# A change to a kernel

A Trainium2 kernel in raw Bass. Each change is traced through the code before it is run; then its result is given, and at the end why.

## The inputs

From the reference program:

~~~python
D_MODEL = 1024
BATCH = 1
SEQ = 256
DEPTH = 1
GRID_W = 64
CTX_LEN = 256
NH_M = 4
DQK_M = D_MODEL // 8
DV_M = D_MODEL // 4
MLSTM_CHUNK = 128
NH_D = 8
DH_D = D_MODEL // 16
Q_BLOCK = 128
ROPE_BASE = 10000.0
N_EXPERTS = 32
TOP_K = 4
D_FF = D_MODEL
SWIGLU_LIMIT = 7.0
SWIGLU_ALPHA = 1.702
EXPERT_BLOCK = 128
NORM_EPS = 1e-6
SPLIT_SIZES = (NH_M * DQK_M, NH_M * DQK_M, NH_M * DV_M, 4 * NH_M, NH_M * DV_M,
               NH_D * 2 * DH_D, NH_D * 2 * DH_D, NH_D * 2 * DH_D, D_MODEL, D_MODEL)
IN_COLS = sum(SPLIT_SIZES)
DEPTH_2 = 2
N_META = 16
BLOCK = 128
PAD = BLOCK - N_META
D_RNN = D_MODEL
LRU_BLOCKS = 8
LRU_BS = D_RNN // LRU_BLOCKS
LRU_C = 8.0
CONV_A = 4
N_Q_HEADS = 16
N_KV_HEADS = 2
HEAD_DIM = 64
Q_PER_KV = N_Q_HEADS // N_KV_HEADS
WINDOW = 128
Q_DIM = N_Q_HEADS * HEAD_DIM
KV_DIM = N_KV_HEADS * HEAD_DIM
EVEN_IN = 2 * D_RNN + Q_DIM + 2 * KV_DIM
EVEN_MIX = D_RNN + Q_DIM
D_SSM = 2 * D_MODEL
SSD_HEADDIM = 64
SSD_HEADS = D_SSM // SSD_HEADDIM
def setup_inputs(seed=0):
    out = dict(first_inputs(seed))
    for name, value in second_inputs(seed + 1).items():
        if name != "x":
            out[name + "_2"] = value
    return out
def setup_inputs(seed=0):
    import zlib
    import numpy as np
    out = dict(_drawn_inputs(seed))
    spreads = {}
    factors = {'mlstm_norm_g': 15.088,
     'diff_norm_g': 9.536,
     'router_b': 3.156,
     'exp_b1': 8.0,
     'exp_b2': 37.553,
     'l0_lru_b_a_2': 40.372,
     'l0_lru_b_x_2': 8.0,
     'l0_ffn_conv_b_2': 5.439,
     'l1_ssm_conv_b_2': 7.747,
     'l1_ffn_conv_b_2': 8.0,
     'norm2_g': 2.673}
    for name, (base, spread) in spreads.items():
        noise = np.random.default_rng([zlib.crc32(name.encode()), seed]).standard_normal(out[name].shape)
        drawn = base * np.exp(spread * noise) if base else spread * noise
        out[name] = jnp.asarray(drawn.astype(out[name].dtype))
    for name, factor in factors.items():
        out[name] = (out[name] * factor).astype(out[name].dtype)
    return out
~~~

## The kernel

This version passes the check below. Parts that the changes do not touch are left out, as marked.

~~~python
import math
from contextlib import ExitStack
import concourse.bass as bass
from concourse import mybir
import numpy as np
F32 = mybir.dt.float32
I32 = mybir.dt.int32
U32 = mybir.dt.uint32
ALU = mybir.AluOpType
ACT = mybir.ActivationFunctionType
AX_X = mybir.AxisListType.X
P = 128
D = 1024
KT = D // P
T = 256
TT = T // P
EPS = 1e-6
NH_M, DV_M = 4, 256
NH_D, DH_D = 8, 64
LAM_INIT = 0.8 - 0.6 * math.exp(-0.3 * 0)
GRID_W, ROPE_BASE = 64, 10000.0
NE, TOPK, FF = 32, 4, 1024
# ... lines 23 to 33 left out
ITEMS, STARTS = [], []
# ... lines 35 to 55 left out
ROW_BANKS = (2, 3, 6)
META = 16
L = META + T
HEADS2, HD = 16, 64
# ... lines 60 to 62 left out
DS = 2 * D
ST = DS // P
SH, SG = 32, 8
CT = 32
LRU_C = 8.0
TOK = [(0, 128), (128, 128), (256, 16)]
SEG = [0, 272, 416]
STRIP = 432
R = 6
UW = 2048
NL = 2
def layout(items):
    at, out = 0, {}
# ... lines 76 to 79 left out
PARAM, NPARAM = layout([
# ... lines 81 to 83 left out
    ("lru_lam", 8), ("sinks", HEADS2), ("f0_pre", 8), ("f0_post", 8), ("f0_cw", 3 * 44), ("f0_cb", 44),
    ("l1_pre", 8), ("l1_post", 8), ("ssm_cw", 4 * CT), ("ssm_cb", CT), ("dt_bias", 1), ("a_log", 1),
    ("d_skip", ST), ("gnorm", ST), ("f1_pre", 8), ("f1_post", 8), ("f1_cw", 3 * 44), ("f1_cb", 44)])
# ... lines 87 to 93 stand in the diff
    def put(name, value):
        at, n = CONST[name]
        out[:, at:at + n] = np.asarray(value, np.float32).reshape(-1, n)
# ... lines 97 to 128 left out
    pen = np.full((P, 3, L), PEN_OFF)
    for i, (t0, n) in enumerate(TOK):
# ... lines 131 to 135 left out
        pen[:n, i] = np.where(band, -dist, np.where(meta, -np.minimum(dist, P), PEN_OFF))
    put("pen", np.concatenate([pen[:, i, :t0 + n] for i, (t0, n) in enumerate(TOK)], axis=1))
    strip = np.zeros((P, STRIP))
# ... lines 139 to 144 stand in the diff
    a = np.asarray(a, np.float32).reshape(-1, P)
# ... lines 146 to 148 left out
    def put(name, value):
        at, n = PARAM[name]
        out[:, at:at + n] = np.asarray(value).reshape(-1, n)
# ... lines 152 to 191 left out
    kt = k // P // parts
# ... lines 193 to 198 left out
def lay_out(i):
# ... lines 200 to 227 left out
    for n in (0, 1):
        out[f"w_up{n}"] = units(interleave(i[f"l{n}_ffn_w_up_2"]))
# ... lines 230 to 236 stand in the diff
        self.eng, self.sem, self.n = eng, sem, 0
# ... lines 238 to 243 left out
        self.eng, self.sem, self.i, self.per, self.n = eng, sem, i, per, 0
# ... lines 245 to 253 left out
def program(nc, dram, out):
    with ExitStack() as ctx:
        def sb(name, shape, dt=F32):
            return ctx.enter_context(nc.sbuf_tensor(name, shape, dt))
        sems = {}
        def sem(name):
            if name not in sems:
                sems[name] = ctx.enter_context(nc.semaphore(name))
            return sems[name]
# ... lines 263 to 268 left out
        small = sb("small", [P, 512])
        bank = ctx.enter_context(nc.psum_tensor("bank", [P, 8, 512], F32))
# ... lines 271 to 273 left out
        def take(*shape, at=None):
            n = int(np.prod(shape))
            a = Place.at if at is None else at
            if at is None:
                Place.at += n
            Place.top = max(Place.top, a + n)
            assert a + n <= ARENA, (a + n, ARENA)
            v = arena[:, a:a + n]
            if len(shape) == 2:
                v = v.rearrange("p (a b) -> p a b", a=shape[0])
            if len(shape) == 3:
                v = v.rearrange("p (a b c) -> p a b c", a=shape[0], b=shape[1])
            return v
        def prm(name, a=0, n=1):
            at = PARAM[name][0] + a
            return par[:, at:at + n]
        def cst(name, a=0, n=None):
            at, size = CONST[name]
            return con[:, at + a:at + a + (size if n is None else n)]
        ident, ones = cst("ident"), cst("ones")
        stream = []
        for name, first, last in (("w_ada", 0, KT), ("w_proj", 0, 24), ("w_ada", KT, 3 * KT), ("w_merge", 0, 16),
                                  ("w_out", 0, 4)):
# ... lines 297 to 344 left out
        def tile_out(eng, at, last_in_unit):
            if last_in_unit:
                at.unit += 1
                eng.wait_ge(sem("unit_used"), at.unit)
            else:
                at.tile += 1
                eng.wait_ge(sem("tile_done"), at.tile)
            b = at.out % NL
            at.out += 1
            return bank[:, 6 + b, :], sem(f"bank_read{b}")
        def tile_skip(at, last_in_unit):
            if last_in_unit:
                at.unit += 1
            else:
                at.tile += 1
            at.out += 1
        def project(pe, at, n_units, rhs, n):
            for _ in range(n_units):
                s = slot_filled(pe, at)
                for c in range(2):
                    o = out_bank(pe, at)
                    for k in range(KT):
                        mm = pe.matmul(o[:, 0:n], ring[:, s, k * 256 + c * P:k * 256 + (c + 1) * P], rhs(k),
                                       start=(k == 0), stop=(k == KT - 1))
                    mm.then_inc(sem("tile_done") if c == 0 else sem("unit_used"), 1)
                at.unit += 1
        def project_tokens(pe, at, n_units, lhs, tiles):
            for _ in range(n_units):
                s = slot_filled(pe, at)
                for t in range(tiles):
                    o = out_bank(pe, at)
                    for k in range(KT):
                        mm = pe.matmul(o[:, 0:256], lhs(k, t), ring[:, s, k * 256:(k + 1) * 256],
# ... lines 378 to 393 stand in the diff
                act.activation(dst(k), src(k), ACT.Square).then_inc(sem("squares"), 1)
        def norm_sums(pe, at, sq, n, tiles=KT):
            for k in range(tiles):
                pe.wait_ge(sem("squares"), at.norm + k + 1)
# ... lines 398 to 400 left out
        def norm_root(act, at, dst, n, width):
            at.norm += 1
            act.wait_ge(sem("norm_sum"), at.norm)
            act.activation(dst, bank[:, NB_NORM, 0:n], ACT.Sqrt, bias=cst("eps"), scale=1.0 / width)\
               .then_inc(sem("norm_root"), 1)
        def norm_inverse(dve, at, chain, rs):
            at.norm += 1
            dve.wait_ge(sem("norm_root"), at.norm)
            chain(dve.reciprocal(rs, rs))
        def phase(eng, n):
            eng.drain().then_inc(sem("phase"), 1)
            eng.wait_ge(sem("phase"), 4 * n)
# ... lines 413 to 435 left out
        mrow = take(2, 2 * T)
# ... lines 437 to 446 left out
        gt1 = sb("gt1", [P, 4, 16])
# ... lines 448 to 479 left out
        Place.at = 30720
# ... lines 481 to 504 left out
        Place.at = 0
# ... lines 506 to 509 left out
        second = Place.at
# ... lines 511 to 524 left out
        Place.at = second
# ... lines 526 to 529 left out
        Place.at = second
        zs = take(ST, L)
        xb = take(CT, L)
        xt = take(3, DS)
        dtr = take(L)
        csr = take(L)
        dt1 = take(L)
# ... lines 537 to 549 stand in the diff
        ssk = sb("ssk", [P, 2, 3])
        lru1 = sb("lru1", [P, KT])
        lru2 = sb("lru2", [P, KT])
        lru3 = sb("lru3", [P, KT])
        nlru = sb("nlru", [P, KT])
        dtc = sb("dtc", [P, 3, SH])
        csc = sb("csc", [P, 3, SH])
        acl = sb("acl", [P, 2])
        wg = sb("wg", [P, KT, 16])
        wr = sb("wr", [P, KT, NE])
        wdt = sb("wdt", [P, KT, SH])
        block = ctx.enter_context(nc.Block())
        @block.sync
        def _(sp):
# ... lines 564 to 579 left out
                    sp.wait_ge(sem("phase"), 4 * 4)
# ... lines 581 to 608 left out
            sp.wait_ge(sem("phase"), 4 * LAST_PHASE)
# ... lines 610 to 612 left out
        def _(act):
# ... lines 614 to 626 left out
            for k in range(KT):
                act.activation(sq.rearrange("p a (b c) -> p (a b) c", c=512)[:, k, 0:T], xT[:, k, :], ACT.Square)
                act.activation(sq.rearrange("p a (b c) -> p (a b) c", c=512)[:, k, T:2 * T], ctxT[:, k, :],
                               ACT.Square).then_inc(sem("squares"), 1)
# ... lines 631 to 633 left out
            act.activation(ada[:, 0, :], bank[:, 6, :], ACT.Copy).then_inc(sem("ada_copied"), 1)
# ... lines 635 to 640 left out
            def copy_tiles(n_units, dst, width, func=ACT.Copy):
                for n in range(2 * n_units):
                    o, free = tile_out(act, at, n % 2 == 1)
                    act.activation(dst(n), o[:, 0:width], func).then_inc(free, 1)
            def copy_tokens(n_units, dst):
                for n in range(n_units):
                    for t in range(4):
                        o, free = tile_out(act, at, t == 3)
# ... lines 649 to 668 stand in the diff
                act.wait_ge(sem("arg_ready"), i + 1)
# ... lines 670 to 672 left out
                act.activation(emt[:, i % 2, :], bank[:, 2 + i % 2, T:2 * T], ACT.Exp).then_inc(sem("decay_ready"), 1)
            decay(0)
            for i in range(8):
# ... lines 676 to 678 left out
                act.activation(dabs, bank[:, 5, 0:T], ACT.Abs).then_inc(sem("dabs_ready"), 1)
            at.unit += 2 * KT
            phase(act, 1)
            act.activation(ada[:, :, :], bank[:, 6:8, :], ACT.Copy).then_inc(sem("ada_copied"), 1)
            norm_squares(act, lambda k: aout[:, k, :], lambda k: sq8[:, k, :])
            act.wait_ge(sem("head_sums"), 1)
            act.activation(rs8[:, 0:4, :], bank[:, 0:2, :].rearrange("p a (b c) -> p (a b) c", c=T), ACT.Sqrt,
                           bias=cst("eps"), scale=1.0 / DV_M).then_inc(sem("head_root"), 1)
            phase(act, 2)
            act.wait_ge(sem("lambda_step"), 2)
            act.activation(lamc[:, 2:4], bank[:, 4, 0:2], ACT.Exp).then_inc(sem("lambda_step"), 1)
# ... lines 690 to 712 left out
                           bias=cst("eps"), scale=1.0 / (2 * DH_D)).then_inc(sem("head_root"), 1)
# ... lines 714 to 832 left out
            def result_tiles(parts):
                for k in range(KT):
                    for _ in range(parts - 1):
                        at.unit += 1
                    o, free = tile_out(act, at, True)
                    act.activation(sqb[:, k, :], o[:, 0:L], ACT.Square).then_inc(sem("squares"), 1)
                    act.activation(ym[:, k, :], o[:, 0:L], ACT.Copy).then_inc(free, 1)
                norm_root(act, at, rsb, L, D)
            def ffn():
                pre_norm()
                for j in range(FT):
                    if j >= 2:
                        act.wait_ge(sem("ffn_conv"), at.ffn + j - 1)
                    for c in range(2):
                        o, free = tile_out(act, at, c == 1)
                        act.activation(up[:, j % 2, c, 2:], o[:, 0:L], ACT.Copy).then_inc(free, 1)
                    if j >= 1:
                        ffn_gelu(j - 1)
                ffn_gelu(FT - 1)
                at.ffn += FT
# ... lines 853 to 888 left out
            def swa_out(i):
# ... lines 890 to 895 left out
                if i % 2 == 1:
                    act.wait_ge(sem("swa_pv"), i + 1)
                    act.activation(mix[:, 8 + i // 2, :], bank[:, 7, 0:L], ACT.Copy).then_inc(sem("swa_result"), 1)
            for i in range(HEADS2):
                if i == 8:
                    act.wait_ge(sem("lru_ratio"), 8)
                    act.activation(th[:, :, :], th[:, :, :], ACT.Sqrt, scale=2.0).then_inc(sem("lru_root"), 1)
                act.wait_ge(sem("swa_negmax"), i + 1)
                b = i % 2
                for t, (t0, n) in enumerate(TOK):
                    s = sc[0:n, i % 3, SC[t]:SC[t] + t0 + n]
                    act.activation(s, s, ACT.Exp, bias=snm[0:n, b, t:t + 1],
                                   scale=HD ** -0.5, accum_out=sden[0:n, b, t:t + 1])
                act.activation(ssk[:, b, :], snm[:, b, :], ACT.Exp, bias=prm("sinks", i)).then_inc(sem("swa_exp"), 1)
# ... lines 910 to 915 left out
            ffn()
            result_tiles(2)
# ... lines 918 to 926 stand in the diff
            for n in range(CT):
                o, free = tile_out(act, at, n % 2 == 1)
                if n >= 4:
                    act.wait_ge(sem("ssm_conv"), n - 3)
                act.activation(xp[:, n % 4, 3:], o[:, 0:L], ACT.Copy).then_inc(free, 1)
                if n >= 2:
# ... lines 933 to 974 stand in the diff
            chain = Chain(dve, sem("dve_chain"))
# ... lines 976 to 978 left out
            def modulation(g, b):
# ... lines 980 to 982 left out
                bias = prm("ada_b", 16 * g, 16).rearrange("p (q c) -> p q c", q=4)
# ... lines 984 to 991 left out
            for k in range(KT):
                dve.scalar_tensor_tensor(out=u[:, k, lat], in0=xT[:, k, :], scalar=A1[:, 0, k:k + 1],
# ... lines 994 to 1011 stand in the diff
                    seg = slice(a0, a0 + T) if d == 0 else slice(a0 + T - 1, a0 - 1 if a0 else None, -1)
# ... lines 1013 to 1018 left out
            for d in range(2):
                for part in (1, 0):
                    a0 = part * T
                    seg = slice(a0, a0 + T) if d == 0 else slice(a0 + T - 1, a0 - 1 if a0 else None, -1)
                    prev = (2 * T - 1) if d == 0 else T
                    chain(dve.tensor_tensor_scan(out=mrow[0:4, d, seg], data0=arow[0:4, d, seg],
                                                 data1=arow[0:4, d, seg],
                                                 initial=0.0 if part else mrow[0:4, d, prev:prev + 1],
# ... lines 1027 to 1033 stand in the diff
                for c in range(4):
# ... lines 1035 to 1048 left out
            def divide(i):
# ... lines 1050 to 1056 left out
                ins.then_inc(sem("m_fin"), 1)
# ... lines 1058 to 1064 stand in the diff
                    decay_args(i + 1)
# ... lines 1066 to 1165 left out
            dve.tensor_scalar(perm[0:2 * NE, :], cst("ranks")[0:2 * NE, :], rank[0:2 * NE, :], None, ALU.is_equal)\
# ... lines 1167 to 1173 left out
            chain(dve.tensor_tensor(over[0:1, :], bank[0:1, 7, 2 * NE:3 * NE], cst("caps")[0:1, :], ALU.subtract))
# ... lines 1175 to 1251 left out
                dve.tensor_scalar(over[:, :], cst("caps"), -2.0 * GROUP, None, ALU.add).then_inc(sem("more_start"), 1)
# ... lines 1253 to 1304 left out
            def post_norm(g):
                norm_inverse(dve, at, chain, rsb)
                for k in range(KT):
                    ins = dve.scalar_tensor_tensor(out=ym[:, k, :], in0=ym[:, k, :], scalar=prm(g, k), in1=rsb,
                                                   op0=ALU.mult, op1=ALU.mult)
                chain(ins)
                chain(dve.tensor_tensor(hT[:, :, :], hT[:, :, :], ym[:, :, :], ALU.add))
            def conv(dst, src, w, b, taps, last):
                chain(dve.tensor_scalar(dst, src[:, 0:L], w(0), b, ALU.mult, ALU.add))
                for k in range(1, taps):
                    ins = dve.scalar_tensor_tensor(out=dst, in0=src[:, k:k + L], scalar=w(k), in1=dst,
                                                   op0=ALU.mult, op1=ALU.add)
                    if k < taps - 1 or last is None:
                        chain(ins)
                    else:
                        ins.then_inc(last, 1)
# ... lines 1321 to 1365 left out
                    ins = dve.scalar_tensor_tensor(out=sc[0:n, i % 3, a:a + w], in0=cst("pen", a, w)[0:n, :],
                                                   scalar=cst("slope", i, 1)[0:n, :],
                                                   in1=bank[0:n, 2 * (i % 3) + part, 0:w], op0=ALU.mult, op1=ALU.add)
# ... lines 1369 to 1413 left out
            post_norm("f0_post")
            phase(dve, 13)
# ... lines 1416 to 1430 stand in the diff
            dve.wait_ge(sem("dt_step"), 3)
            log1p(dve, chain, dt1[0:SH, :], dt2[0:SH, :], dt3[0:SH, :])
            chain(dve.scalar_tensor_tensor(out=dtr[0:SH, :], in0=dtr[0:SH, :], scalar=0.0, in1=dt1[0:SH, :],
                                           op0=ALU.max, op1=ALU.add))
            chain(dve.tensor_scalar(dt1[0:SH, :], dtr[0:SH, :], acl[0:SH, 0:1], -1.0, ALU.mult, ALU.mult))
# ... lines 1436 to 1502 stand in the diff
                phase(pool, n)
            pool.dma_start(b1r[0:NE, :], dram["b1rows"]).then_inc(sem("b1_loaded"), 16)
# ... lines 1505 to 1511 stand in the diff
            at = Count()
# ... lines 1513 to 1540 left out
            for t in range(4):
# ... lines 1542 to 1566 stand in the diff
            pe.wait_ge(sem("bank_read1"), at.out // 2)
# ... lines 1568 to 1605 left out
                pe.wait_ge(sem("squares"), at.norm + k + 1)
# ... lines 1607 to 1645 left out
                pe.wait_ge(sem("squares"), at.norm + k + 1)
# ... lines 1647 to 1866 left out
            def post_norm():
                norm_sums(pe, at, lambda k: sqb[:, k, :], L)
            def ffn():
                pre_norm()
                project(pe, at, FT, ub_k, L)
                at.ffn += FT
                pe.wait_ge(sem("ffn_act"), at.ffn)
                project_deep(pe, at, 2, FT // 2, lambda k: actF[:, k, :], L)
                post_norm()
# ... lines 1876 to 1920 left out
            for i in range(HEADS2):
# ... lines 1922 to 1926 left out
                for c, (s0, m) in enumerate(TOK):
                    for t in range(c, 3):
                        t0, n = TOK[t]
# ... lines 1930 to 1939 left out
            ffn()
# ... lines 1941 to 2006 stand in the diff
    chain(dve.tensor_tensor(s, s, e, ALU.mult))
# ... lines 2008 to 2010 left out
        chain(dve.scalar_tensor_tensor(out=q, in0=q, scalar=1.0 / n, in1=e, op0=ALU.add, op1=ALU.mult))
    chain(dve.scalar_tensor_tensor(out=q, in0=q, scalar=1.0, in1=s, op0=ALU.add, op1=ALU.mult))
# ... lines 2013 to 2025 left out
~~~

## The check

Each version is built for the chip and then run in the instruction-level simulator with its race detector on. The run must end, and the outputs must be finite and agree with the reference within bounds. A version can fail by a data race, a semaphore race, a deadlock, NaN or inf, wrong values, a read of memory that it has not written, or a refusal by the build. The simulator fills memory that was never written with NaN and refuses most reads of bytes that still belong to an earlier tile.

## Change 1, to the kernel above

~~~diff
--- before.py
+++ after.py
@@ -87,7 +87,7 @@
 CONST, NCONST = layout([
     ("ident", P), ("ones", P), ("before", P), ("perm", P), ("mask", 2 * 512), ("cos", T), ("sin", T),
     ("slot", GROUP * max(CAPACITY)), ("iota", 2 * NE), ("tie", NE), ("tie_col", 1), ("half", 1), ("expert", 1),
-    ("ranks", 2 * NE), ("caps", NE), ("slope", HEADS2), ("pen", 3 * P + L), ("causal", STRIP), ("eps", 1)])
+    ("ranks", 2 * NE), ("caps", NE), ("slope", HEADS2), ("pen", 3 * P + L), ("causal", STRIP), ("gsel", 2 * SG - 1), ("eps", 1)])
 PEN_OFF = -1.0e30
 def constants():
     out = np.zeros((P, NCONST), np.float32)
@@ -139,6 +139,7 @@
     for i, (t0, n) in enumerate(TOK):
         strip[:, SEG[i]:SEG[i] + L - t0] = (p + t0) <= np.arange(t0, L)[None, :]
     put("causal", strip)
+    put("gsel", np.arange(2 * SG - 1)[None, :] == SG - 1)
     put("eps", np.full((P, 1), EPS))
     return out
 def columns(a):
@@ -230,7 +231,8 @@
         out[f"w_down{n}"] = deep_units(i[f"l{n}_ffn_w_down_2"], 2)
     return {name: np.ascontiguousarray(a) for name, a in out.items()}
 ARENA = 31744
-LAST_PHASE = 20
+LAST_PHASE = 17
+DECAYS = 6
 MERGE0 = (48, 40, 64)
 class Chain:
     def __init__(self, eng, sem):
@@ -378,16 +380,20 @@
                                        start=(k == 0), stop=(k == KT - 1))
                     mm.then_inc(sem("tile_done") if t < tiles - 1 else sem("unit_used"), 1)
                 at.unit += 1
-        def project_deep(pe, at, parts, kt, rhs, n, outs=KT):
-            for _ in range(outs):
+        def project_deep(pe, at, parts, kt, rhs, n, outs=KT, first=None):
+            for out in range(outs):
                 o = out_bank(pe, at)
                 for part in range(parts):
                     s = slot_filled(pe, at)
                     for k in range(kt):
+                        if out == 0 and first is not None:
+                            first(part * kt + k)
                         mm = pe.matmul(o[:, 0:n], ring[:, s, k * P:(k + 1) * P], rhs(part * kt + k),
                                        start=(part == 0 and k == 0), stop=(part == parts - 1 and k == kt - 1))
                     mm.then_inc(sem("unit_used"), 1)
                     at.unit += 1
+        def x_turns(u):
+            return (2 * u - 2, 2 * u - 1) if 1 <= u <= 6 else ()
         NB_NORM = 5
         def norm_squares(act, src, dst, tiles=KT):
             for k in range(tiles):
@@ -537,13 +543,15 @@
         dt2 = take(L)
         dt3 = take(L)
         strips = Place.at
-        cbm = take(2, STRIP)
-        dec = take(2, STRIP)
-        wts = take(2, STRIP)
+        cbm = take(2, SEG[2])
+        dec = take(DECAYS, SEG[2])
+        dec3 = take(SH, META)
+        cbm3 = take(SG, META)
         xp = take(4, L + 3, at=strips)
         xv = take(4, L, at=strips + 4 * (L + 3))
-        sq16 = take(ST, L, at=second + ST * L)
-        rs16 = take(SG, L, at=second + 2 * ST * L)
+        assert strips + 4 * (2 * L + 3) <= strips + (2 + DECAYS) * SEG[2]
+        diag = small[:, :].rearrange("p (h t) -> p h t", h=SH)
+        rs8g = dt1
         smx = sb("smx", [P, 2, 3])
         snm = sb("snm", [P, 2, 3])
         sden = sb("sden", [P, 2, 3])
@@ -649,20 +657,20 @@
                         act.activation(dst[:, t, n * 256:(n + 1) * 256], o[:, 0:256], ACT.Copy).then_inc(free, 1)
             copy_tiles(2, lambda n: qm[:, n, :], T)
             copy_tiles(2, lambda n: km[:, n, :], 2 * T)
-            act.wait_ge(sem("gates_biased"), 1)
+            act.wait_ge(sem("gate_step"), 2)
             chain(act.activation(gt1[:, :, :], gtok[:, :, :], ACT.Abs))
-            act.activation(gt1[:, :, :], gt1[:, :, :], ACT.Exp, scale=-1.0).then_inc(sem("gate_exp"), 1)
+            act.activation(gt1[:, :, :], gt1[:, :, :], ACT.Exp, scale=-1.0).then_inc(sem("gate_step"), 1)
             copy_tokens(4, vm)
-            act.wait_ge(sem("gates_turned"), 1)
+            act.wait_ge(sem("gate_step"), 5)
             for d in range(2):
                 for kind in range(2):
                     ins = act.activation(grow[0:4, d, kind, :], bank[0:4, 2 * d + kind, :], ACT.Copy)
-            ins.then_inc(sem("grow_ready"), 1)
+            ins.then_inc(sem("gate_step"), 1)
             copy_tiles(4, lambda n: og[:, n, :], T, ACT.Sigmoid)
             copy_tiles(4, lambda n: qd[:, n, :], T)
-            act.wait_ge(sem("acol_turned"), 1)
+            act.wait_ge(sem("gate_step"), 8)
             act.activation(acol[:, :, :, :], bank[:, 4, 0:32].rearrange("p (a b c) -> p a b c", a=2, b=4),
-                           ACT.Copy).then_inc(sem("acol_ready"), 1)
+                           ACT.Copy).then_inc(sem("gate_step"), 1)
             copy_tiles(4, lambda n: kd[:, n, :], 2 * T)
             copy_tokens(4, vd)
             def decay(i):
@@ -918,9 +926,20 @@
             phase(act, 13)
             phase(act, 14)
             pre_norm()
+            act.wait_ge(sem("dt_step"), 2)
+            act.activation(acl[0:SH, 0:1], prm("a_log")[0:SH, :], ACT.Exp)
+            chain(act.activation(dt1[0:SH, :], dtr[0:SH, :], ACT.Abs))
+            act.activation(dt1[0:SH, :], dt1[0:SH, :], ACT.Exp, scale=-1.0).then_inc(sem("dt_step"), 1)
             for n in range(ST):
                 o, free = tile_out(act, at, n % 2 == 1)
                 act.activation(zs[:, n, :], o[:, 0:L], ACT.Silu).then_inc(free, 1)
+            act.wait_ge(sem("dt_step"), 6)
+            for c, (t0, n) in enumerate(TOK):
+                act.activation(csc[0:n, c, :], bank[0:n, 2, c * 64:c * 64 + SH], ACT.Copy, scale=-1.0)
+                ins = act.activation(dtc[0:n, c, :], bank[0:n, 2, c * 64 + SH:c * 64 + 2 * SH], ACT.Copy)
+            ins.then_inc(sem("dt_step"), 1)
+            act.wait_ge(sem("dt_step"), 8)
+            act.activation(dec3[0:META, :, :], dec3[0:META, :, :], ACT.Exp).then_inc(sem("dt_step"), 1)
             def conv_silu(n):
                 act.wait_ge(sem("ssm_conv"), n + 1)
                 act.activation(xb[:, n, :], xv[:, n % 4, :], ACT.Silu).then_inc(sem("ssm_silu"), 1)
@@ -933,42 +952,31 @@
                     conv_silu(n - 2)
             conv_silu(CT - 2)
             conv_silu(CT - 1)
-            act.wait_ge(sem("dt_step"), 2)
-            act.activation(acl[0:SH, 0:1], prm("a_log")[0:SH, :], ACT.Exp)
-            chain(act.activation(dt1[0:SH, :], dtr[0:SH, :], ACT.Abs))
-            act.activation(dt1[0:SH, :], dt1[0:SH, :], ACT.Exp, scale=-1.0).then_inc(sem("dt_step"), 1)
             phase(act, 15)
-            for b in range(8):
-                t = b // 4
-                act.wait_ge(sem("x_turned"), b + 1)
-                act.activation(xt[:, t, (b % 4) * 512:(b % 4 + 1) * 512], bank[:, b % 2, :], ACT.Copy)\
-                   .then_inc(sem("x_turn_read"), 1)
-            for b in range(8, 12):
-                act.wait_ge(sem("x_turned"), b + 1)
-                act.activation(xt[0:META, 2, (b % 4) * 512:(b % 4 + 1) * 512], bank[0:META, b % 2, :], ACT.Copy)\
-                   .then_inc(sem("x_turn_read"), 1)
-            act.wait_ge(sem("dt_turned"), 1)
-            for c, (t0, n) in enumerate(TOK):
-                act.activation(csc[0:n, c, :], bank[0:n, 2, c * 64:c * 64 + SH], ACT.Copy, scale=-1.0)
-                act.activation(dtc[0:n, c, :], bank[0:n, 2, c * 64 + SH:c * 64 + 2 * SH], ACT.Copy)
+            def ssm_square(n):
+                act.wait_ge(sem("ssm_gated"), n + 1)
+                act.activation(xb[:, n, :], zs[:, n, :], ACT.Square).then_inc(sem("squares"), 1)
+            for h in range(SH):
+                act.wait_ge(sem("ssm_rows"), h + 1)
+                if h >= DECAYS:
+                    act.wait_ge(sem("ssm_y"), (h - DECAYS) // 2 + 1)
+                for c, (t0, n) in enumerate(TOK[0:2]):
+                    seg = slice(SEG[c], SEG[c] + L - t0)
+                    ins = act.activation(dec[:, h % DECAYS, seg], bank[:, ROW_BANKS[h % 3], seg], ACT.Exp,
+                                         bias=csc[:, c, h:h + 1])
+                ins.then_inc(sem("ssm_decay"), 1)
+                if h % 2 == 1 and h >= 7:
+                    ssm_square((h - 7) // 2)
+            for n in range(ST - 3, ST):
+                ssm_square(n)
+            act.wait_ge(sem("group_step"), 1)
+            act.activation(rs8g[0:SG, :], bank[0:SG, 1, 0:L], ACT.Sqrt, bias=cst("eps")[0:SG, :], scale=1.0 / (DS // SG))\
+               .then_inc(sem("group_step"), 1)
+            result_tiles(1)
             phase(act, 16)
-            for h in range(SH):
-                act.wait_ge(sem("ssm_args"), h + 1)
-                act.activation(dec[:, h % 2, 0:SEG[2]], dec[:, h % 2, 0:SEG[2]], ACT.Exp)
-                act.activation(dec[0:META, h % 2, SEG[2]:], dec[0:META, h % 2, SEG[2]:], ACT.Exp)\
-                   .then_inc(sem("ssm_decay"), 1)
-            phase(act, 17)
-            norm_squares(act, lambda k: zs[:, k, :], lambda k: sq16[:, k, :], ST)
-            for g in range(SG):
-                act.wait_ge(sem("group_sums"), g + 1)
-                act.activation(rs16[:, g, :], bank[:, g, 0:L], ACT.Sqrt, bias=cst("eps"), scale=1.0 / (DS // SG))\
-                   .then_inc(sem("group_root"), 1)
-            phase(act, 18)
-            result_tiles(1)
-            phase(act, 19)
             ffn()
             result_tiles(2)
-            phase(act, 20)
+            phase(act, 17)
         @block.vector
         def _(dve):
             at = Count()
@@ -994,18 +1002,18 @@
                                          in1=rs[:, lat], op0=ALU.mult, op1=ALU.mult)
                 dve.scalar_tensor_tensor(out=u[:, k, T:2 * T], in0=ctxT[:, k, :], scalar=A1[:, 1, k:k + 1],
                                          in1=rs[:, T:2 * T], op0=ALU.mult, op1=ALU.mult).then_inc(sem("u_scaled"), 1)
-            dve.wait_ge(sem("gates_done"), 1)
+            dve.wait_ge(sem("gate_step"), 1)
             for t in range(4):
                 ins = dve.tensor_tensor(gtok[:, t, :], bank[:, 4, t * 16:(t + 1) * 16], prm("gate_b", 0, 16), ALU.add)
-            ins.then_inc(sem("gates_biased"), 1)
-            dve.wait_ge(sem("gate_exp"), 1)
+            ins.then_inc(sem("gate_step"), 1)
+            dve.wait_ge(sem("gate_step"), 3)
             log1p(dve, chain, gt1[:, :, :], gt2[:, :, :], gt3[:, :, :])
             for d in range(2):
                 chain(dve.scalar_tensor_tensor(out=gtok[:, :, 8 * d + 4:8 * d + 8], in0=gtok[:, :, 8 * d + 4:8 * d + 8],
                                                scalar=0.0, in1=gt1[:, :, 8 * d + 4:8 * d + 8],
                                                op0=ALU.min, op1=ALU.subtract))
-            dve.memset(mrow[0:4, :, :], 0.0).then_inc(sem("logf_ready"), 1)
-            dve.wait_ge(sem("grow_ready"), 1)
+            dve.memset(mrow[0:4, :, :], 0.0).then_inc(sem("gate_step"), 1)
+            dve.wait_ge(sem("gate_step"), 6)
             for d in range(2):
                 for part, init in ((1, None), (0, T)):
                     a0 = part * T
@@ -1027,7 +1035,7 @@
                                                  op0=ALU.max, op1=ALU.max))
             chain(dve.tensor_scalar(crow[0:4, :, 0, :], mrow[0:4, :, 0:T], -1.0, None, ALU.mult))
             dve.tensor_tensor(crow[0:4, :, 1, :], crow[0:4, :, 0, :], brow[0:4, :, 0:T], ALU.subtract)\
-               .then_inc(sem("rows_ready"), 1)
+               .then_inc(sem("gate_step"), 1)
             def decay_args(i):
                 h, d = i // 2, i % 2
                 dve.wait_ge(sem("m_rows"), i + 1)
@@ -1058,7 +1066,7 @@
                 dve.wait_ge(sem("m_fin"), i + 1)
                 if d == 1:
                     chain(dve.tensor_tensor(aout[:, 2 * h:2 * h + 2, :], aout[:, 2 * h:2 * h + 2, :], tmp, ALU.add))
-            dve.wait_ge(sem("acol_ready"), 1)
+            dve.wait_ge(sem("gate_step"), 9)
             decay_args(0)
             for i in range(8):
                 if i < 7:
@@ -1416,15 +1424,6 @@
             chain(dve.memset(xp[:, :, 0:3], 0.0))
             phase(dve, 14)
             pre_norm("l1_pre")
-            for n in range(ST):
-                tile_skip(at, n % 2 == 1)
-            for n in range(CT):
-                o, free = tile_out(dve, at, n % 2 == 1)
-                dve.wait_ge(free, (at.out + 1) // NL)
-                if n >= 4:
-                    dve.wait_ge(sem("ssm_silu"), n - 3)
-                conv(xv[:, n % 4, :], xp[:, n % 4, :], lambda k: prm("ssm_cw", k * CT + n), prm("ssm_cb", n), 4,
-                     sem("ssm_conv"))
             dve.wait_ge(sem("dt_step"), 1)
             dve.tensor_scalar(dtr[0:SH, :], bank[0:SH, 4, 0:L], prm("dt_bias")[0:SH, :], None, ALU.add)\
                .then_inc(sem("dt_step"), 1)
@@ -1436,67 +1435,78 @@
             chain(dve.memset(dt2[0:SH, :], 0.0))
             chain(dve.tensor_tensor_scan(out=csr[0:SH, :], data0=dt1[0:SH, :], data1=dt2[0:SH, :], initial=0.0,
                                          op0=ALU.add, op1=ALU.add))
+            dve.tensor_tensor(diag[0:SH, :, :], csr[0:SH, T:L].unsqueeze(1).to_broadcast([SH, SH, META]),
+                              ident[0:SH, 0:SH].unsqueeze(2).to_broadcast([SH, SH, META]), ALU.mult)\
+               .then_inc(sem("dt_step"), 1)
+            dve.wait_ge(sem("dt_step"), 7)
+            chain(dve.tensor_tensor(dec3[0:META, :, :], bank[0:META, 3, :].rearrange("p (h t) -> p h t", h=SH),
+                                    csc[0:META, 2, :].unsqueeze(2).to_broadcast([META, SH, META]), ALU.add))
+            dve.tensor_scalar(dec3[0:META, :, :], dec3[0:META, :, :], 0.0, None, ALU.min).then_inc(sem("dt_step"), 1)
+            def read_x(i):
+                cb, c = i // 3, i % 3
+                n = TOK[c][1]
+                dve.wait_ge(sem("x_turned"), i + 1)
+                dve.tensor_tensor(xt[0:n, c, cb * 512:(cb + 1) * 512].rearrange("p (h d) -> p h d", d=HD),
+                                  bank[0:n, i % 2, :].rearrange("p (h d) -> p h d", d=HD),
+                                  dtc[0:n, c, 8 * cb:8 * cb + 8].unsqueeze(2).to_broadcast([n, 8, HD]), ALU.mult)\
+                   .then_inc(sem("x_turn_read"), 1)
+            for n in range(ST):
+                tile_skip(at, n % 2 == 1)
+            for n in range(CT):
+                o, free = tile_out(dve, at, n % 2 == 1)
+                dve.wait_ge(free, (at.out + 1) // NL)
+                if n >= 4:
+                    dve.wait_ge(sem("ssm_silu"), n - 3)
+                conv(xv[:, n % 4, :], xp[:, n % 4, :], lambda k: prm("ssm_cw", k * CT + n), prm("ssm_cb", n), 4,
+                     sem("ssm_conv"))
+                if n >= ST and n % 2 == 1:
+                    for i in x_turns((n - ST) // 2):
+                        read_x(i)
             phase(dve, 15)
-            phase(dve, 16)
-            def ssm_args(h):
+            dve.wait_ge(sem("ssm_cb"), 1)
+            chain(dve.tensor_tensor(cbm3[0:META, :, :], bank[0:META, 6, 0:SG * META].rearrange("p (g t) -> p g t", g=SG),
+                                    cst("causal", SEG[2], META)[0:META, :].unsqueeze(1).to_broadcast([META, SG, META]), ALU.mult))
+            dve.wait_ge(sem("dt_step"), 9)
+            dve.tensor_tensor(dec3[0:META, :, :].rearrange("p (g j) t -> p g j t", g=SG),
+                              dec3[0:META, :, :].rearrange("p (g j) t -> p g j t", g=SG),
+                              cbm3[0:META, :, :].unsqueeze(2).to_broadcast([META, SG, SH // SG, META]), ALU.mult)\
+               .then_inc(sem("cb_read"), 1)
+            def ssm_weights(h):
+                g = h // 4
                 if h % 4 == 0:
-                    g = h // 4
-                    dve.wait_ge(sem("ssm_cb"), g + 1)
-                    m = cst("causal")
-                    dve.tensor_tensor(cbm[:, g % 2, 0:SEG[2]], bank[:, g % 2, 0:SEG[2]], m[:, 0:SEG[2]], ALU.mult)
-                    dve.tensor_tensor(cbm[0:META, g % 2, SEG[2]:], bank[0:META, g % 2, SEG[2]:STRIP],
-                                      m[0:META, SEG[2]:STRIP], ALU.mult).then_inc(sem("cb_read"), 1)
-                dve.wait_ge(sem("ssm_rows"), h + 1)
-                if h >= 2:
-                    dve.wait_ge(sem("ssm_weights"), h - 1)
-                for c, (t0, n) in enumerate(TOK):
-                    ins = dve.tensor_scalar(dec[0:n, h % 2, SEG[c]:SEG[c] + L - t0],
-                                            bank[0:n, ROW_BANKS[h % 3], SEG[c]:SEG[c] + L - t0],
-                                            csc[0:n, c, h:h + 1], 0.0, ALU.add, ALU.min)
-                ins.then_inc(sem("ssm_args"), 1)
-            def ssm_weights(h):
+                    dve.wait_ge(sem("ssm_cb"), g + 2)
+                    dve.tensor_tensor(cbm[:, g % 2, :], bank[:, 0, 0:SEG[2]], cst("causal", 0, SEG[2]), ALU.mult)\
+                       .then_inc(sem("cb_read"), 1)
                 dve.wait_ge(sem("ssm_decay"), h + 1)
-                dve.wait_ge(sem("cb_read"), h // 4 + 1)
-                if h >= 2:
-                    dve.wait_ge(sem("ssm_y"), h - 1)
-                for c, (t0, n) in enumerate(TOK):
-                    seg = slice(SEG[c], SEG[c] + L - t0)
-                    ins = dve.scalar_tensor_tensor(out=wts[0:n, h % 2, seg], in0=dec[0:n, h % 2, seg],
-                                                   scalar=dtc[0:n, c, h:h + 1], in1=cbm[0:n, (h // 4) % 2, seg],
-                                                   op0=ALU.mult, op1=ALU.mult)
-                ins.then_inc(sem("ssm_weights"), 1)
+                dve.wait_ge(sem("cb_read"), g + 2)
+                dve.scalar_tensor_tensor(out=dec[:, h % DECAYS, :], in0=dec[:, h % DECAYS, :], scalar=1.0,
+                                         in1=cbm[:, g % 2, :], op0=ALU.min, op1=ALU.mult).then_inc(sem("ssm_weights"), 1)
             def ssm_result(n):
-                dve.wait_ge(sem("ssm_y"), 2 * n + 2)
+                dve.wait_ge(sem("ssm_y"), n + 1)
                 dve.scalar_tensor_tensor(out=xb[:, n, :], in0=xb[:, n, :], scalar=prm("d_skip", n),
                                          in1=bank[:, 4 + n % 2, 0:L], op0=ALU.mult, op1=ALU.add)\
                    .then_inc(sem("ssm_y_read"), 1)
-                dve.wait_ge(sem("ssm_y_read"), n + 1)
-                chain(dve.tensor_tensor(zs[:, n, :], zs[:, n, :], xb[:, n, :], ALU.mult))
-            ssm_args(0)
             for h in range(SH):
-                if h < SH - 1:
-                    ssm_args(h + 1)
                 ssm_weights(h)
-                if h % 2 == 0 and h >= 2:
-                    ssm_result(h // 2 - 1)
-            ssm_result(SH // 2 - 1)
-            phase(dve, 17)
-            for g in range(SG):
-                dve.wait_ge(sem("group_root"), g + 1)
-                chain(dve.reciprocal(rs16[:, g, :], rs16[:, g, :]))
-                for n in (2 * g, 2 * g + 1):
-                    chain(dve.scalar_tensor_tensor(out=zs[:, n, :], in0=zs[:, n, :], scalar=prm("gnorm", n),
-                                                   in1=rs16[:, g, :], op0=ALU.mult, op1=ALU.mult))
-            phase(dve, 18)
+                if h % 2 == 1 and h >= 3:
+                    ssm_result((h - 3) // 2)
+            ssm_result(ST - 1)
+            dve.wait_ge(sem("group_step"), 2)
+            dve.reciprocal(rs8g[0:SG, :], rs8g[0:SG, :]).then_inc(sem("group_step"), 1)
+            for n in range(ST):
+                g = n // 2
+                dve.wait_ge(sem("group_spread"), g + 1)
+                dve.scalar_tensor_tensor(out=zs[:, n, :], in0=zs[:, n, :], scalar=prm("gnorm", n),
+                                         in1=bank[:, g % 6, 0:L], op0=ALU.mult, op1=ALU.mult).then_inc(sem("zs_ready"), 1)
             for k in range(KT):
                 tile_skip(at, True)
             post_norm("l1_post")
-            phase(dve, 19)
+            phase(dve, 16)
             ffn(1)
             at.unit += 2 * KT
             at.out += KT
             post_norm("f1_post")
-            phase(dve, 20)
+            phase(dve, 17)
         @block.gpsimd
         def _(pool):
             for n in range(1, 5):
@@ -1505,7 +1515,12 @@
             pool.dma_start(b2r[0:NE, :], dram["b2rows"]).then_inc(sem("b2_loaded"), 16)
             phase(pool, 5)
             pool.memset(ys[:, :, :], 0.0).then_inc(sem("ys_cleared"), 1)
-            for n in range(6, LAST_PHASE + 1):
+            for n in range(6, 16):
+                phase(pool, n)
+            for n in range(ST):
+                pool.wait_ge(sem("ssm_y_read"), n + 1)
+                pool.tensor_tensor(zs[:, n, :], zs[:, n, :], xb[:, n, :], ALU.mult).then_inc(sem("ssm_gated"), 1)
+            for n in range(16, LAST_PHASE + 1):
                 phase(pool, n)
         @block.tensor
         def _(pe):
@@ -1542,25 +1557,25 @@
                 for k in range(KT):
                     mm = pe.matmul(bank[:, 4, t * 16:(t + 1) * 16], u_tok(k, t), wg[:, k, :],
                                    start=(k == 0), stop=(k == KT - 1))
-            mm.then_inc(sem("gates_done"), 1)
+            mm.then_inc(sem("gate_step"), 1)
             project(pe, at, 2, u_lat, T)
             project(pe, at, 2, u_all, 2 * T)
             project_tokens(pe, at, 4, u_tok, 4)
-            pe.wait_ge(sem("logf_ready"), 1)
+            pe.wait_ge(sem("gate_step"), 4)
             for d in range(2):
                 for kind in range(2):
                     for t in range(4):
                         c = 8 * d + 4 * kind
                         mm = pe.transpose(bank[0:4, 2 * d + kind, t * P:(t + 1) * P], gtok[:, t, c:c + 4], ident)
-            mm.then_inc(sem("gates_turned"), 1)
+            mm.then_inc(sem("gate_step"), 1)
             project(pe, at, 4, u_lat, T)
             project(pe, at, 4, u_lat, T)
-            pe.wait_ge(sem("rows_ready"), 1)
+            pe.wait_ge(sem("gate_step"), 7)
             for d in range(2):
                 for c in range(4):
                     mm = pe.transpose(bank[:, 4, (4 * d + c) * 4:(4 * d + c) * 4 + 4],
                                       arow[0:4, d, c * P:(c + 1) * P], cst("ident")[0:4, 0:4])
-            mm.then_inc(sem("acol_turned"), 1)
+            mm.then_inc(sem("gate_step"), 1)
             project(pe, at, 4, u_all, 2 * T)
             project_tokens(pe, at, 4, u_tok, 4)
             pe.wait_ge(sem("bank_read0"), at.out // 2)
@@ -1941,66 +1956,96 @@
             phase(pe, 13)
             phase(pe, 14)
             pre_norm()
-            project(pe, at, 24, ub_k, L)
             for k in range(KT):
                 mm = pe.matmul(bank[0:SH, 4, 0:L], wdt[:, k, :], ub[:, k, :], start=(k == 0), stop=(k == KT - 1))
             mm.then_inc(sem("dt_step"), 1)
-            phase(pe, 15)
-            for b in range(12):
-                t0, n = TOK[b // 4]
-                if b >= 2:
-                    pe.wait_ge(sem("x_turn_read"), b - 1)
-                for c in range(4):
-                    mm = pe.transpose(bank[0:n, b % 2, c * P:(c + 1) * P], xb[:, 4 * (b % 4) + c, t0:t0 + n], ident)
-                mm.then_inc(sem("x_turned"), 1)
+            project(pe, at, ST // 2, ub_k, L)
+            pe.wait_ge(sem("dt_step"), 4)
+            pe.matmul(bank[0:META, 3, :], ones[0:SH, 0:META], diag[0:SH, :, :], start=True, stop=True).then_inc(sem("dt_step"), 1)
             for c, (t0, n) in enumerate(TOK):
                 pe.transpose(bank[0:n, 2, c * 64:c * 64 + SH], csr[0:SH, t0:t0 + n], ident[0:SH, 0:SH])
                 mm = pe.transpose(bank[0:n, 2, c * 64 + SH:c * 64 + 2 * SH], dtr[0:SH, t0:t0 + n], ident[0:SH, 0:SH])
-            mm.then_inc(sem("dt_turned"), 1)
-            phase(pe, 16)
+            mm.then_inc(sem("dt_step"), 1)
+            def turn_x(i):
+                cb, (t0, n) = i // 3, TOK[i % 3]
+                if i >= 2:
+                    pe.wait_ge(sem("x_turn_read"), i - 1)
+                if i % 3 == 0:
+                    pe.wait_ge(sem("ssm_silu"), 4 * cb + 4)
+                for c in range(4):
+                    mm = pe.transpose(bank[0:n, i % 2, c * P:(c + 1) * P], xb[:, 4 * cb + c, t0:t0 + n], ident)
+                mm.then_inc(sem("x_turned"), 1)
+            project(pe, at, ST // 2, ub_k, L)
+            for step in range(SG):
+                project(pe, at, 1, ub_k, L)
+                for i in x_turns(step):
+                    turn_x(i)
+            phase(pe, 15)
+            for g in range(SG):
+                mm = pe.matmul(bank[0:META, 6, g * META:(g + 1) * META], xb[:, ST + g, T:L], xb[:, ST + SG + g, T:L],
+                               start=True, stop=True)
+            mm.then_inc(sem("ssm_cb"), 1)
             def ssm_rows(h):
                 if h % 4 == 0:
                     g = h // 4
-                    if g >= 2:
-                        pe.wait_ge(sem("cb_read"), g - 1)
-                    for c, (t0, n) in enumerate(TOK):
-                        mm = pe.matmul(bank[0:n, g % 2, SEG[c]:SEG[c] + L - t0], xb[:, ST + g, t0:t0 + n],
+                    if g >= 1:
+                        pe.wait_ge(sem("cb_read"), g + 1)
+                    for c, (t0, n) in enumerate(TOK[0:2]):
+                        mm = pe.matmul(bank[:, 0, SEG[c]:SEG[c] + L - t0], xb[:, ST + g, t0:t0 + n],
                                        xb[:, ST + SG + g, t0:L], start=True, stop=True)
                     mm.then_inc(sem("ssm_cb"), 1)
+                if h == 2:
+                    pe.wait_ge(sem("cb_read"), 1)
                 if h >= 3:
-                    pe.wait_ge(sem("ssm_args"), h - 2)
-                for c, (t0, n) in enumerate(TOK):
-                    mm = pe.matmul(bank[0:P, ROW_BANKS[h % 3], SEG[c]:SEG[c] + L - t0],
+                    pe.wait_ge(sem("ssm_decay"), h - 2)
+                for c, (t0, n) in enumerate(TOK[0:2]):
+                    mm = pe.matmul(bank[:, ROW_BANKS[h % 3], SEG[c]:SEG[c] + L - t0],
                                    cst("ident", h, 1)[0:SH, :].to_broadcast([SH, P]), csr[0:SH, t0:L],
                                    start=True, stop=True)
                 mm.then_inc(sem("ssm_rows"), 1)
-            ssm_rows(0)
-            ssm_rows(1)
-            for h in range(SH):
-                if h < SH - 2:
-                    ssm_rows(h + 2)
-                pe.wait_ge(sem("ssm_weights"), h + 1)
-                n, s = h // 2, 64 * (h % 2)
-                if n >= 2 and h % 2 == 0:
+            def group_sum(n):
+                pe.wait_ge(sem("squares"), at.norm + n + 1)
+                mm = pe.matmul(bank[0:SG, 1, 0:L], cst("gsel", SG - 1 - n // 2, SG), xb[:, n, :],
+                               start=(n == 0), stop=(n == ST - 1))
+                if n == ST - 1:
+                    mm.then_inc(sem("group_step"), 1)
+            for h in range(3):
+                ssm_rows(h)
+            for n in range(ST):
+                for h in (2 * n + 3, 2 * n + 4):
+                    if h < SH:
+                        ssm_rows(h)
+                pe.wait_ge(sem("ssm_weights"), 2 * n + 2)
+                if n >= 2:
                     pe.wait_ge(sem("ssm_y_read"), n - 1)
                 for c, (t0, m) in enumerate(TOK):
-                    mm = pe.matmul(bank[s:s + 64, 4 + n % 2, t0:L], xt[0:m, c, h * HD:(h + 1) * HD],
-                                   wts[0:m, h % 2, SEG[c]:SEG[c] + L - t0], start=(c == 0), stop=(c == 2),
-                                   skip_group_check=True)
+                    for h in (2 * n, 2 * n + 1):
+                        w = dec[:, h % DECAYS, SEG[c]:SEG[c] + L - t0] if c < 2 else dec3[0:META, h, :]
+                        s = 64 * (h % 2)
+                        mm = pe.matmul(bank[s:s + 64, 4 + n % 2, t0:L], xt[0:m, c, h * HD:(h + 1) * HD], w,
+                                       start=(c == 0), stop=(c == 2), skip_group_check=True)
                 mm.then_inc(sem("ssm_y"), 1)
+                if n >= 4:
+                    group_sum(n - 4)
+            for n in range(ST - 4, ST):
+                group_sum(n)
+            at.norm += ST
+            def spread(g):
+                pe.matmul(bank[:, g % 6, 0:L], cst("ident", g, 1)[0:SG, :].to_broadcast([SG, P]), rs8g[0:SG, :],
+                          start=True, stop=True).then_inc(sem("group_spread"), 1)
+            def first_out(k):
+                pe.wait_ge(sem("zs_ready"), k + 1)
+                if k == 4:
+                    spread(6)
+                    spread(7)
+            pe.wait_ge(sem("group_step"), 3)
+            for g in range(6):
+                spread(g)
+            project_deep(pe, at, 1, ST, lambda k: zs[:, k, :], L, first=first_out)
+            post_norm()
+            phase(pe, 16)
+            ffn()
             phase(pe, 17)
-            for g in range(SG):
-                for n in (2 * g, 2 * g + 1):
-                    pe.wait_ge(sem("squares"), at.norm + n + 1)
-                    mm = pe.matmul(bank[:, g, 0:L], ones, sq16[:, n, :], start=(n % 2 == 0), stop=(n % 2 == 1))
-                mm.then_inc(sem("group_sums"), 1)
-            at.norm += ST
-            phase(pe, 18)
-            project_deep(pe, at, 1, ST, lambda k: zs[:, k, :], L)
-            post_norm()
-            phase(pe, 19)
-            ffn()
-            phase(pe, 20)
 def log1p(dve, chain, e, s, q):
     chain(dve.tensor_scalar(s, e, 2.0, None, ALU.add))
     chain(dve.reciprocal(s, s))
~~~

### Trace

1. Hunks in order.
- Constants: `gsel`, 15 columns, with a 1 in column 7. LAST_PHASE 20 to 17, DECAYS 6.
- `project_deep` gains `first`; `x_turns` is new.
- Arena: `cbm` 2x416, `dec` 6x416, `dec3` 512, `cbm3` 128. `wts`, `sq16` and `rs16` go. `diag` views `small`; `rs8g` is `dt1`.
- Gate semaphores merge into `gate_step` on ACT, DVE and PE.
- ACT: dt work moves before the z tiles; decays read PSUM directly; squares, group root and result tiles share the stage.
- DVE: dt work moves before the conv; `read_x` scales x by dt; `cbm3`/`dec3`, new weights, group norm from PSUM.
- Pool: gating multiply.
- PE: dt matmul first, turns within projection, pair-wise y, `group_sum`, `spread`.

2. Can `gate_step` be met by a different increment? PE raises it to 1, DVE waits 1 and makes 2, ACT waits 2 and makes 3, DVE 3 to 4, PE 4 to 5, ACT 5 to 6, DVE 6 to 7, PE 7 to 8, ACT 8 to 9, DVE waits 9. Each increment follows a wait for its predecessor, so each value has one meaning.

3. `dt_step`: PE 1, DVE 2, ACT 3, DVE (`diag`) 4, PE matmul 5, PE transposes 6, ACT 7, DVE 8, ACT 9, DVE waits 9. Values 5 and 6 both come from PE, whose matmuls complete in program order, and only 6 and above is awaited next. PE projects 8 units before its wait for 4; ACT drains those 16 tiles before its wait for 6. DVE needs neither. No cycle.

4. Arena space. `xp` and `xv` cover 4*275+4*272 = 2188 columns from `strips`. `dec3` begins at 832+2496 = 3328, so early writing of `dec3` misses the conv buffers; `dec` slots are first written after phase 15. The stage takes 3968 columns against 2592 before. The columns after `second` are 4352+8704+6144+1360+3968 = 24528, so `second` must be at most 7216. The lines that set it are left out, so this total cannot be formed. `diag` needs 32*16 = 512 columns, exactly `small`; other users of `small` are partly unseen.

5. `dec3` values: ones times `diag` gives csr[h, T+t] on 16 partitions in bank 3, 512 fp32, one bank. Adding `csc` (negated csr), min 0, Exp, then `cbm3` by group h//4 gives the old weight without dt. Dt now sits in `xt`, while `xb` stays unscaled for `d_skip`. The algebra holds. The broadcast operand has three free dimensions (8, 4, 16), within a three-pattern tensor_tensor.

6. Turns. x_turns(1) = (0,1), x_turns(6) = (10,11): twelve. PE at u=1, after tiles 18 and 19, needs `ssm_silu` 4, long met. DVE at n=19 finishes its conv, then waits `x_turned` 1 and 2. At u=2 PE waits `x_turn_read` 1, then 2 for i=3. At u=5, i=9 needs `ssm_silu` 16; ACT issues silu 15 after tile 17. Could PE and DVE block each other? Projection u needs ACT reads of earlier tiles, and ACT needs `ssm_conv` values from convs DVE has already passed. No cycle. Banks 0 and 1 alternate and are protected by `x_turn_read`. Weight order stays 8+8+8 = 24 units. The load wait for `wdt`, now read earlier, is in left-out lines.

7. CB and rows. After phase 15, eight matmuls fill 128 columns of bank 6, `ssm_cb` = 1. Rows 0, 1, 2 go to banks 2, 3, 6; row 2 waits `cb_read` 1, raised by the DVE operation that follows the bank 6 read. Row 3 reuses bank 2 after `ssm_decay` 1. Row 4 loads CB of group 1 into bank 0 after `cb_read` 2, raised by weights(0). `ssm_cb` is then g+2, as DVE awaits.

8. Main loop, n=0: rows 3 and 4, then `ssm_weights` 2, y of heads 0 and 1, `ssm_y` 1. ACT at h=6 writes slot 0 after `ssm_y` 1, which covers both PE reads and, through them, DVE's write. At h=7 ACT also waits `ssm_gated` 1: result(0) follows weights(3), whose decay is done, and Pool follows. Middle, n=8: rows 19 and 20 need decays 17 and 18; decay(17) needs `ssm_y` 6, done. `ssm_y_read` 7 comes after weights(15). group_sum(4) needs square(4), issued after decay(15). Last, n=15: no rows, weights 32, y 16; then group_sum 12 to 15, with squares 13 to 15 outside ACT's loop and result(15) after DVE's. All are reachable.

9. Y accumulation: c is outer and heads alternate in partitions 0-63 and 64-127 of one bank. PSUM bits are per quadrant by the Trainium skill's PSUM page, so the two starts do not disturb each other. Columns 0:272, 128:272 and 256:272 accumulate correctly, and `dec3` supplies all 16 columns.

10. Is dropping the clamp before Exp harmful? For t < s inside a block the argument csr[t]-csr[s] is positive, over as many as 127 steps, so Exp may be very large and can reach inf. The next reader is `scalar=1.0, in1=cbm..., op0=ALU.min, op1=ALU.mult`. min(inf, 1) = 1, and the mask contributes 0, so no inf times 0 arises. Causal arguments are at most 0 up to rounding. Outputs stay finite. What remains is whether an intermediate inf is itself refused; the printed check demands finite outputs, and the input ranges are not shown.

11. Pool multiply touches only SBUF. It waits `ssm_y_read` n+1, then ACT squares into `xb[:, n]` after `ssm_gated`. B and C occupy slots 16 to 31, untouched. PE reads the squares after `squares`.

12. Group norm. The `gsel` slice at 7-n//2 puts the 1 in column n//2. Bank 1 has no other user then. `group_step` goes PE 1, ACT 2, DVE 3. DVE's 3 follows result(15) and ACT's decays, so spreads 0 to 5 may overwrite banks 0 to 5. spread(6) and spread(7) reuse banks 0 and 1 after `zs_ready` 5, meaning zs 0 to 4 are done; zs 0 to 3 were those banks' readers. DVE continues with zs 5 to 11 meanwhile. Bank 5 is taken by post_norm after `zs_ready` 16.

13. Phases: ACT, DVE, Pool and PE each reach 17, and sync waits 68. Pool passes 15, gates, then joins 16. The removed waits on old semaphores go with their increments in the printed lines.

14. No certain fault is found. The riskiest new accesses are the decay slots, closed by `act.wait_ge(sem("ssm_y"), (h - DECAYS) // 2 + 1)`, and the unclamped Exp, closed for outputs by `op0=ALU.min`. Remaining doubts are an intermediate inf, unseen arena space and left-out aliases. The forecast is a pass.

Verdict before the run: it passes the check (chance of passing: 69 in 100).

### Result

The version produced NaN or inf.

~~~text
NonfiniteError: dt.float32@bank_set+3344:[[4096, 128], [1, 144]]_acted has 57 nonfinite elements, 0.30924479166666663%
~~~

## Trying a fix

Step 10 left this open. Offset 3344 is 6*512+272, so the tensor is bank 6, second segment, 144 columns; 57 of its 18432 Exp results are nonfinite and refused before `op0=ALU.min`. The argument needs its clamp before Exp; a Relu on ACT supplies that and spares DVE.

~~~diff
--- before.py
+++ after.py
@@ -936,5 +936,5 @@
             act.wait_ge(sem("dt_step"), 6)
             for c, (t0, n) in enumerate(TOK):
-                act.activation(csc[0:n, c, :], bank[0:n, 2, c * 64:c * 64 + SH], ACT.Copy, scale=-1.0)
+                act.activation(csc[0:n, c, :], bank[0:n, 2, c * 64:c * 64 + SH], ACT.Copy)
                 ins = act.activation(dtc[0:n, c, :], bank[0:n, 2, c * 64 + SH:c * 64 + 2 * SH], ACT.Copy)
             ins.then_inc(sem("dt_step"), 1)
@@ -963,7 +963,9 @@
                 for c, (t0, n) in enumerate(TOK[0:2]):
                     seg = slice(SEG[c], SEG[c] + L - t0)
-                    ins = act.activation(dec[:, h % DECAYS, seg], bank[:, ROW_BANKS[h % 3], seg], ACT.Exp,
-                                         bias=csc[:, c, h:h + 1])
-                ins.then_inc(sem("ssm_decay"), 1)
+                    ins = act.activation(dec[:, h % DECAYS, seg], bank[:, ROW_BANKS[h % 3], seg], ACT.Relu,
+                                         bias=csc[:, c, h:h + 1], scale=-1.0)
+                chain(ins)
+                act.activation(dec[:, h % DECAYS, :], dec[:, h % DECAYS, :], ACT.Exp, scale=-1.0)\
+                   .then_inc(sem("ssm_decay"), 1)
                 if h % 2 == 1 and h >= 7:
                     ssm_square((h - 7) // 2)
@@ -1441,5 +1443,5 @@
             dve.wait_ge(sem("dt_step"), 7)
             chain(dve.tensor_tensor(dec3[0:META, :, :], bank[0:META, 3, :].rearrange("p (h t) -> p h t", h=SH),
-                                    csc[0:META, 2, :].unsqueeze(2).to_broadcast([META, SH, META]), ALU.add))
+                                    csc[0:META, 2, :].unsqueeze(2).to_broadcast([META, SH, META]), ALU.subtract))
             dve.tensor_scalar(dec3[0:META, :, :], dec3[0:META, :, :], 0.0, None, ALU.min).then_inc(sem("dt_step"), 1)
             def read_x(i):
~~~

With `csc` now csr itself, no longer negated, Relu gives max(csr[s] - csr[t], 0), and Exp with scale -1.0 stays within 0 to 1, so no inf can form. The `dec3` subtraction keeps its old value. `chain` orders the in-place read, and `ssm_decay` still follows the PSUM read. No space or semaphore step is added beyond the chain count. The remaining risk is a later fault, in the group norm or in left-out aliases, that the run had not reached. Chance of passing: 80 in 100.

The patched version passed the check.

The run confirms that no inf arises once the argument is clamped before Exp; the patched version was not run on a chip. The patch cures the fault and keeps the clamp on ACT. It gives up the single Exp straight from PSUM: ACT makes one more pass per head and waits on `chain` between the two. The later `ALU.min` with 1.0 becomes redundant. DVE could clamp before Exp instead, as before the change.

## Why change 1 failed

The rule comes from the message: a nonfinite activation result is refused, even if discarded later. The row matmul also computes the masked entries with t < s, where the argument is positive; past about 88.7, fp32 Exp is inf. Before the change, `csc[0:n, c, h:h + 1], 0.0, ALU.add, ALU.min` stood before Exp. By the code, the later min and mask turn a true inf into 0, so a chip would likely give right values (not run).

The trace in hindsight. Step 10 found the exact place and closed it for the outputs only, resting on "the printed check demands finite outputs". The check also lists "NaN or inf" among the failures without limiting it to outputs, and the message shows that an inf in an intermediate activation result already fails.

Step 10 also left the size open because input ranges were not shown. The removed `ALU.add, ALU.min` before Exp was the warning: on masked entries it kept the argument at or below 0, and `dec3` still keeps its `0.0, None, ALU.min` before Exp. A decay averaging just 0.7 per step over 127 steps already passes 88.7. Printed code alone does not prove that size, but it makes overflow the leading risk; step 14 ranked it as a remaining doubt and forecast a pass.

The turn order of step 6, the `ssm_y` values of step 8, the `gate_step` values of step 2 and the `group_step` values of step 12 hold, and the patched version passed with them unchanged.

To carry over. When a change moves a clamp from before an Exp to after it, bound the argument over the masked entries as well, and treat an inf on the way as a failure of this check even where a later min and mask discard it.
